# A change to a kernel

A Trainium2 kernel in Tile. Each change is traced through the code before it is run; then its result is given, and at the end why.

## The inputs

From the reference program:

~~~python
D_MODEL = 1024
BATCH = 1
SEQ = 512
DEPTH = 1
HEAD_DIM = 64
MEM_LEN = 256
GRID_W = 64
NA_HEADS = D_MODEL // (2 * HEAD_DIM)
NA_WIN_ROWS = 8
NA_WIN_COLS = 16
DIL_PAIRS = ((128, 1), (512, 4), (2048, 16))
DIL_GROUPS = len(DIL_PAIRS)
DIL_HEADS_PER_GROUP = D_MODEL // (4 * HEAD_DIM)
DIL_HEADS = DIL_GROUPS * DIL_HEADS_PER_GROUP
DIL_BLOCK = 128
MEM_HEADS = 4
T5_BUCKETS = 32
T5_MAX_DIST = 1024
N_GROUPS = 4
EXPERTS_PER_GROUP = 8
N_EXPERTS = N_GROUPS * EXPERTS_PER_GROUP
TOP_K = 2
D_EXPERT = D_MODEL // 2
MOE_BLOCK = 256
EPS = 1e-6
NEG_INF = -1e30
NA_W = NA_HEADS * HEAD_DIM
DIL_W = DIL_HEADS * HEAD_DIM
DIL_OUT_W = DIL_HEADS_PER_GROUP * HEAD_DIM
MEM_W = MEM_HEADS * HEAD_DIM
IN_COLS = 3 * NA_W + 3 * DIL_W + MEM_W
MIX_W = NA_W + DIL_OUT_W + MEM_W
IN_SPLITS = (NA_W, 2 * NA_W, 3 * NA_W, 3 * NA_W + DIL_W, 3 * NA_W + 2 * DIL_W, 3 * NA_W + 3 * DIL_W)
kernel_name = 'hybrid_natten_dilated_memory_hmoe_encoder'
_drawn_inputs = setup_inputs
def setup_inputs(seed: int = 0) -> dict:
    key = jax.random.key(seed)
    ks = jax.random.split(key, 18)
    f32 = jnp.float32
    def nrm(k, shape, sc):
        return jax.random.normal(k, shape, f32) * sc
    L = DEPTH
    return {
        'x': nrm(ks[0], (BATCH, SEQ, D_MODEL), 1.0),
        'mem': nrm(ks[1], (BATCH, MEM_LEN, D_MODEL), 1.0),
        'g_mix': 1.0 + nrm(ks[2], (L, D_MODEL), 0.02),
        'w_in': nrm(ks[3], (L, D_MODEL, IN_COLS), D_MODEL ** -0.5),
        'qk_gain': 1.0 + nrm(ks[4], (L, 3, 2, HEAD_DIM), 0.02),
        'na_rpb': nrm(ks[5], (L, NA_HEADS, 2 * NA_WIN_ROWS - 1, 2 * NA_WIN_COLS - 1), 0.1),
        't5_table': nrm(ks[6], (T5_BUCKETS, DIL_HEADS), 0.1),
        'g_mem': 1.0 + nrm(ks[7], (L, D_MODEL), 0.02),
        'w_mem_kv': nrm(ks[8], (L, D_MODEL, 2 * MEM_W), D_MODEL ** -0.5),
        'w_out': nrm(ks[9], (L, MIX_W, D_MODEL), MIX_W ** -0.5),
        'g_ffn': 1.0 + nrm(ks[10], (L, D_MODEL), 0.02),
        'w_r1': nrm(ks[11], (L, D_MODEL, N_GROUPS), D_MODEL ** -0.5),
        'b_r1': nrm(ks[12], (L, N_GROUPS), 0.01),
        'w_r2': nrm(ks[13], (L, D_MODEL, N_EXPERTS), D_MODEL ** -0.5),
        'b_r2': nrm(ks[14], (L, N_EXPERTS), 0.01),
        'w1': nrm(ks[15], (L, N_EXPERTS, D_MODEL, D_EXPERT), D_MODEL ** -0.5),
        'w3': nrm(ks[16], (L, N_EXPERTS, D_MODEL, D_EXPERT), D_MODEL ** -0.5),
        'w2': nrm(ks[17], (L, N_EXPERTS, D_EXPERT, D_MODEL), D_EXPERT ** -0.5),
    }
def setup_inputs(seed=0):
    import zlib
    import numpy as np
    out = dict(_drawn_inputs(seed))
    spreads = {}
    factors = {'g_mix': 3.76,
     'qk_gain': 4.464,
     'na_rpb': 2.933,
     't5_table': 3.163,
     'g_mem': 8.0,
     'b_r1': 23.648,
     'b_r2': 31.448,
     'g_ffn': 8.0}
    for name, (base, spread) in spreads.items():
        noise = np.random.default_rng([zlib.crc32(name.encode()), seed]).standard_normal(out[name].shape)
        drawn = base * np.exp(spread * noise) if base else spread * noise
        out[name] = jnp.asarray(drawn.astype(out[name].dtype))
    for name, factor in factors.items():
        out[name] = (out[name] * factor).astype(out[name].dtype)
    return out
~~~

## The kernel

This version passes the check below. Parts that the changes do not touch are left out, as marked.

~~~python
import math
from contextlib import ExitStack
import numpy as np
import concourse.bass as bass
import concourse.tile as tile
from concourse import mybir
from concourse.act_sets import SETS
from concourse.masks import make_identity
from concourse._compat import with_exitstack
F32 = mybir.dt.float32
F32R = mybir.dt.float32r
BF16 = mybir.dt.bfloat16
# ... lines 13 to 17 left out
PS = bass.MemoryType.PSUM
DR = bass.MemoryType.DRAM
P = 128
S = 512
D = 1024
KT = D // P
M = 256
NE = 32
NPAIR = 16
CAP = 64
FAR = 1024
# ... lines 29 to 35 stand in the diff
QA, KA, VA, QD, KD, VD, QM = 0, 512, 1024, 1536, 2304, 3072, 3840
@with_exitstack
def tile_encoder(ctx: ExitStack, tc, x, mem, g_mix, g_mem, g_ffk, w_in, w_kv, w_out, gains,
                 na_tab, dil_tab, w_r, b_r, w1, w3, w2, out):
    nc = tc.nc
    V = nc.vector
# ... lines 42 to 48 stand in the diff
        return cst.tile([P, 4, n], F32, name=name, tag="x", padded_shape=[P, 4, D])
    rk = ctx.enter_context(tc.tile_pool(name="rk", bufs=1))
    big = ctx.enter_context(tc.tile_pool(name="big", bufs=1))
    BUFS = {"q": 1, "g": 2, "h": 4, "b": 1, "m": 2, "k0": 1, "k1": 1, "k2": 1, "va": 1}
    x_sb = xtile("x_sb")
    gx = cst.tile([P, KT], F32, name="gx")
    gm = cst.tile([P, KT], F32, name="gm")
    gfk = cst.tile([P, 2, KT], F32, name="gfk")
    gn = cst.tile([P, 6], F32, name="gn")
# ... lines 58 to 63 left out
    ident = cst.tile([P, P], F32, name="ident")
    make_identity(nc, ident)
    keep = ExitStack()
    r1 = keep.enter_context(tc.tile_pool(name="r1", bufs=1))
    def granule(kind, name, dt=F32):
        return big.tile([P, 4, 512], dt, name=name, tag=kind, bufs=BUFS[kind])
# ... lines 70 to 72 left out
    for tag, n in (("kvm", 4), ("qTm", 4), ("dtmp", 2), ("vt", 2), ("vt", 2)):
        r3.tile([P, n * 256], F32, name="place", tag=tag, bufs=2 if tag == "vt" else 1)
    r2 = att_stack.enter_context(tc.tile_pool(name="r2", bufs=1, side="right"))
    for tag, n, bufs in (("sq", 256, 1), ("pr", 512, 4), ("dst", 96, 2), ("rst", 16, 2), ("nat", 32, 2), ("mrg", 48, 2),
                         ("al", 16, 1), ("acl", 16, 2), ("rw", 12, 5), ("st", 8, 6)):
        for _ in range(bufs):
            r2.tile([P, n], F32, name="place", tag=tag, bufs=bufs)
    wr = r2.tile([P, KT, 36], F32, name="wr")
    br = r2.tile([P, 36], F32, name="br")
    lg = r2.tile([P, 4, 36], F32, name="lgt")
    for tag, n, bufs in (("raw", 256, 4), ("pT", 512, 2)):
        for _ in range(bufs):
            r2.tile([P, n], F32, name="place", tag=tag, bufs=bufs)
# ... lines 86 to 105 left out
    def start(q):
        if q and q[0][0]():
            g = q.pop(0)[1]
            active.append(g)
# ... lines 110 to 116 left out
    def phase():
        for g in sorted(active, key=lambda g: urgency.get(g, 5)):
            advance(g)
    def join(g):
        active.append(g)
# ... lines 122 to 134 left out
    def rstd_ops(st):
        return [
            ("V", 0.07, lambda: V.tensor_scalar(st[:, 1], st[:, 0], 1.0 / D, EPS, op0=ALU.mult, op1=ALU.add)),
            ("A", 0.1, lambda: nc.scalar.activation(st[:, 2], st[:, 1], AF.Ln)),
            ("A", 0.1, lambda: nc.scalar.activation(st[:, 2], st[:, 2], AF.Exp, scale=-0.5)),
            ("V", 0.07, lambda: V.tensor_mul(st[:, 3], st[:, 2], st[:, 2])),
            ("V", 0.07, lambda: V.tensor_mul(st[:, 3], st[:, 3], st[:, 1])),
            ("V", 0.07, lambda: V.tensor_scalar(st[:, 3], st[:, 3], -0.5, 1.5, op0=ALU.mult, op1=ALU.add)),
            ("V", 0.07, lambda: V.tensor_mul(st[:, 3], st[:, 3], st[:, 2])),
        ]
    def rstd_end(st):
        for _, _, op in rstd_ops(st):
# ... lines 147 to 149 left out
    first_w = granule("q", "wq", F32R)
    for tag in [f"mix{a}{c}" for a in range(3) for c in "hl"] + [f"w{i}" for i in range(4, 2 * NW)] + ["mix3h", "mix3l"]:
        r1.tile([P, 512], F32R, name="place", tag=tag)
# ... lines 153 to 160 left out
    def halves(src, dst, eng=None):
        nc.scalar.activation(dst[0], src, AF.Copy)
# ... lines 163 to 165 left out
    class Group:
        def __init__(self, src, col, post, order="nat", steps=4, rows=None, dims=False):
            self.src, self.col, self.post, self.order, self.steps, self.dims = src, col, post, order, steps, dims
            self.left, self.rows = steps, hT if rows is None else rows
# ... lines 170 to 173 left out
        def load(self, parts=1):
            self.raw = granule("g", "wc").rearrange("p a (b c) -> p (a b) c", c=2 * P)
            src = self.src[:, self.col:self.col + 2 * P].rearrange("(k p) c -> p k c", p=P)
            for i in range(0, KT, KT // parts):
                ks = slice(i, i + KT // parts)
                nc.sync.dma_start(self.raw[:, ks], src[:, ks])
        def split(self, q, eng=None):
            s = self.raw[:, 2 * q:2 * q + 2]
            h, l = halves(s, pieces(2 * P), eng)
            for k in range(2):
                self.hi.append(h[:, k])
                self.lo.append(l[:, k])
        def tokens(self, a):
            if self.order == "rot":
                return [slice(a * P - 64, a * P + 64)] if a else [slice(0, 64), slice(S - 64, S)]
            return [slice(a * P, (a + 1) * P)]
        def products(self, a):
            if not self.dims:
                p = bank("pj", 2, "pj")
                for n, tok in enumerate(self.tokens(a)):
                    for k in range(KT):
                        amid.pop((a, k), lambda: None)()
                        th, tl = self.rows["h"][k][:, tok], self.rows["l"][k][:, tok]
# ... lines 197 to 199 left out
                        nc.tensor.matmul(o, tl, self.hi[k], start=False, stop=(k == KT - 1))
                return self.post(self, a, p)
            b, half = a // 2, a % 2
            if half == 0:
                self.p = bank("pj", 2, "pj")
            for k in range(4 * half, 4 * half + 4):
                h, l = self.hi[k][:, b * P:(b + 1) * P], self.lo[k][:, b * P:(b + 1) * P]
                th, tl = self.rows["h"][k], self.rows["l"][k]
                nc.tensor.matmul(self.p, h, th, start=(k == 0), stop=False)
                nc.tensor.matmul(self.p, h, tl, start=False, stop=False)
                nc.tensor.matmul(self.p, l, th, start=False, stop=(k == KT - 1))
            return self.post(self, b, self.p) if half else None
# ... lines 212 to 229 left out
    def qk_post(g, a, p, gi, order, rot, fac, dst):
# ... lines 231 to 237 left out
        nc.scalar.activation(raw.rearrange("p h d -> p (h d)"), p[:, 0:2 * P], AF.Copy)
# ... lines 239 to 241 left out
        V.tensor_scalar(w[:, 0], w[:, 0], rr(a), EPS, op0=ALU.mult, op1=ALU.add)
# ... lines 243 to 245 left out
        nc.scalar.activation(w[:, 1], w[:, 1], AF.Exp, scale=-0.5)
# ... lines 247 to 250 left out
        V.tensor_scalar(w[:, 2], w[:, 2], -0.5, 1.5, op0=ALU.mult, op1=ALU.add)
        V.scalar_tensor_tensor(w[:, 2], w[:, 2], r(a), w[:, 1], op0=ALU.mult, op1=ALU.mult)
        V.tensor_tensor(raw, raw, w[:, 2].unsqueeze(2).to_broadcast([P, 4, 64]), op=ALU.mult)
# ... lines 254 to 256 left out
        for hp in range(2):
            nc.tensor.transpose(q[:, hp * P:(hp + 1) * P], raw[:, 2 * hp:2 * hp + 2].rearrange("p h d -> p (h d)"), ident)
        yield 2
        for hp in range(2):
            for d, s in places(dst[:, hp], q[:, hp * P:(hp + 1) * P], a, order, rot):
                nc.scalar.activation(d, s, AF.Copy, scale=gn[:, gi:gi + 1])
        g.left -= 1
    def v_post(g, a, p, fac, dst):
        yield
        yield 1
        nc.scalar.activation(dst, p[:, 0:2 * P], AF.Copy, scale=fac(a))
        g.left -= 1
    def v_edge(g, p):
        yield
        yield 1
        nc.scalar.activation(box_v["d"][0:64, 0, 0:256], p[0:64, 0:256], AF.Copy, scale=fac[0:64, 0, 0, 0:1])
        nc.scalar.activation(box_v["e"][0:64], p[0:64, 256:512].rearrange("p (h d) -> p h d", h=2), AF.Copy,
                             scale=fac[0:64, 2, 0, 0:1])
        g.left -= 1
    def v_turn(g, b, p, order, fac, dst):
        yield
        yield 0
        vt = r3.tile([P, S], F32, name="vt", tag="vt", bufs=2)
        if order == "cls":
            nc.scalar.activation(vt.rearrange("p (j s) -> p s j", j=4), by_tok(p), AF.Copy)
        else:
            d, s = by_col(vt), by_row(p)
            nc.scalar.activation(d[:, :, 8:64], s[:, :, 0:56], AF.Copy)
            nc.scalar.activation(d[:, :, 0:8], s[:, :, 56:64], AF.Copy)
# ... lines 286 to 290 left out
        for i in range(4):
            nc.tensor.transpose(q[:, i * P:(i + 1) * P], vt[:, i * P:(i + 1) * P], ident)
        yield
        V.tensor_tensor(dst, q.rearrange("p (i c) -> p i c", c=P),
                        fac.unsqueeze(2).to_broadcast([P, 4, P]), op=ALU.mult)
        g.left -= 2
    def logits(qT, kT, q0, ks):
        lg = [bank(f"lg{j}", 1, f"lg{j}") for j in range(2)]
        for k0, n, c0 in ks:
            for j in range(2):
                nc.tensor.matmul(lg[j][:, c0:c0 + n], qT[j * 64:(j + 1) * 64, q0:q0 + P],
                                 kT[j * 64:(j + 1) * 64, k0:k0 + n], start=True, stop=True)
        return lg
    def softmax(lg, bias, lo, hi, pr, st, fill=True):
# ... lines 305 to 318 left out
    def transpose_p(pr, cs):
        q = pt("pT")
        for j in range(2):
            for n, (c, w) in enumerate(cs):
                o = (j * len(cs) + n) * P
                nc.tensor.transpose(q[:w, o:o + P], pr[:, j, c:c + w], ident)
# ... lines 325 to 349 left out
        return r2.tile([P, 2, 256], F32, name=name, tag="pr", bufs=NPR)
# ... lines 351 to 353 left out
    def mix_tiles(k):
        t = granule("m", "mixm", F32R)
        for i in range(2):
            mixh[k // 2 * 2 + i], mixl[k // 2 * 2 + i] = t[:, 2 * i], t[:, 2 * i + 1]
    def mix_store(k, src, a=None):
# ... lines 359 to 366 left out
        nc.scalar.activation(h, src, AF.Copy)
        V.tensor_sub(l, src, h)
    def unit(g, place, a, qT, kT, ks, bias, lo, hi, v, vready, after, last, then=None):
# ... lines 370 to 372 left out
        pr = ptile("pr")
# ... lines 374 to 392 left out
        place = slice(place * P, (place + 1) * P)
        pv(acc[:, place], sv, v, chunks(hi))
        yield
        after(acc, place)
        if last:
            turn[0] += 1
    dt = granule("b", "dt")
    qTd, kTd = {}, {}
    dil = {}
    def dil_unit(hp, g, i, left):
        yield from lg_wait(0, 1)
        if g == 0:
# ... lines 405 to 408 left out
            if hp == 0:
                if i == 0:
                    dil["p"] = granule("m", "dp0")
# ... lines 412 to 438 left out
    def dil_merge(hp, box):
# ... lines 440 to 448 left out
        for j in range(4):
            nc.tensor.transpose(q[0:8, j * P:(j + 1) * P], cl[:, j].rearrange("p g h w -> p (g h w)"), ident)
# ... lines 451 to 456 left out
        for i in range(4):
            nc.tensor.transpose(q[:, i * 8:(i + 1) * 8], row[:, i], ident[0:8, 0:8])
# ... lines 459 to 483 left out
        for i in range(4):
            nc.tensor.transpose(q[0:4, i * P:(i + 1) * P], al[:, i], ident)
# ... lines 486 to 491 left out
        for j in range(4):
            nc.tensor.transpose(q[:, j * 4:(j + 1) * 4], row2[:, j], ident[0:4, 0:4])
# ... lines 494 to 496 left out
        box.append((w, acl))
    def dil_pv(hp, g, i, box, turn_of, vready):
# ... lines 499 to 505 left out
        else:
            pr = dil[hp, 1, i]
            V.tensor_mul(pr, pr, acl[:, i].unsqueeze(3).to_broadcast([P, 2, 2, P]))
# ... lines 509 to 515 left out
        else:
            q = pt("pT")
            for n in range(4):
                nc.tensor.transpose(q[:, n * P:(n + 1) * P], pr[:, n // 2, n % 2], ident)
# ... lines 520 to 535 left out
        if i == 3 and g == 1:
            tmp = r3.tile([P, 512], F32, name="dtmp", tag="dtmp", bufs=1)
            nc.scalar.activation(by_tok(tmp).rearrange("p s j -> p j s"), acc.rearrange("p (j s) -> p j s", j=4), AF.Copy)
# ... lines 539 to 548 left out
    def qk_tile(base, key):
        kind = (base in (QA, KA), key)
        if kind not in qk_pairs:
            qk_pairs[kind] = granule(f"k{key}", "qk")
        i = 2 * (base in (KA, KD))
        return qk_pairs[kind][:, i:i + 2]
    hTg = {c: [granule("h", f"hT{c}{j}", F32R) for j in range(2)] for c in "hl"}
    hT = {c: [g[:, k, :] for g in hTg[c] for k in range(4)] for c in "hl"}
    mT2 = {c: [r1.tile([P, 2, M], F32R, name=f"mT{c}{q}", tag=f"mix{q}{c}") for q in range(4)] for c in "hl"}
    mT = {c: [mT2[c][k // 2][:, k % 2, :] for k in range(KT)] for c in "hl"}
# ... lines 559 to 562 left out
    def qk(base, gi, order, rot, dd, key):
        def post(g, a, p):
            if key not in dd:
                dd[key] = qk_tile(base, key)
                if base == QA:
# ... lines 568 to 570 left out
        return Group(w_in, base + key * 256, post)
# ... lines 572 to 578 left out
    def mem_q(g, a, p):
        if "q" not in mm:
            mm["q"] = r3.tile([P, 2, S], F32, name="qTm", tag="qTm")
        return qk_post(g, a, p, 4, "col", False, facs(0), mm["q"])
    def dil_v(w):
        def post(g, a, p):
            if "d" not in box_v:
                t = xtile("vd")
                box_v["d"], box_v["row"], box_v["e"] = t[:, :, 0:768], t[:, :, 768:768 + P], t[:, 0:2, 768 + P:D]
# ... lines 588 to 593 left out
    def na_v(n):
        def post(g, b, p):
            if "a" not in box_v:
                box_v["a"] = granule("va", "va")
# ... lines 598 to 602 left out
    km, vm = Group(w_kv, 0, mem_k, steps=2, rows=mT), Group(w_kv, M, mem_v, steps=2, rows=mT)
# ... lines 604 to 615 left out
    def dil_logits(hp, g):
        for i in range(4):
            soft_q.append((lambda: gk[2 * g].done and (g == 1 or hp == 0 or turn[0] > TM[1]), dil_unit(hp, g, i, left[hp])))
    def mem_unit(hp, a):
        yield from unit(TM[hp], a, a, mm["q"][:, hp], mm["kv"][:, 0, hp], [(0, M, 0)], None, 0, M,
                        lambda c, j: mm["kv"][:, 1, c, (2 * hp + j) * 64:(2 * hp + j + 1) * 64], lambda: vm.done,
                        lambda acc, place: mix_store(6 + hp, acc) if a == 3 else None, a == 3)
# ... lines 623 to 625 left out
    for hp in range(2):
        for a in range(4):
            soft_q.append((lambda: qm.done and km.done and room(), mem_unit(hp, a)))
    dil_logits(1, 0)
    for hp in range(2):
        dil_logits(hp, 1)
        out_q.append((lambda hp=hp: left[hp][0] == 0, dil_merge(hp, boxes[hp])))
        for g in (1, 0):
            for i in range(4):
                out_q.append((lambda hp=hp: bool(boxes[hp]),
# ... lines 636 to 638 left out
    def na_prefetch(n):
        if n < len(na_order) and n not in nab:
            hp, a = na_order[n]
            lo, hi = NA_KEYS[a]
            if not nab:
                box_v["b"] = rk.tile([P, 2, 2, 256], F32, name="nab", tag="G")
# ... lines 645 to 647 left out
    def na_unit(n, hp, a):
        lo, hi = NA_KEYS[a]
        ks = [(384, 128, 0), (0, 64, 128)] if a == 3 else [(128 * a + lo, hi - lo, lo)]
        def after(acc, place):
            mix_store(hp, acc[:, place], a)
            if hp == 3:
                done_last.append(a)
# ... lines 655 to 658 left out
    for n, (hp, a) in enumerate(na_order):
        soft_q.append((lambda hp=hp: ak[hp // 2].done and room(), na_unit(n, hp, a)))
    st = r2.tile([P, 4, 4], F32, name="rst", tag="rst", bufs=2)
    def rows_turn(a):
        q = [bank(f"lg{j}", 1, "rT") if a % 2 else pt("rT") for j in range(2)]
        for k in range(KT):
            nc.tensor.transpose(q[k // 4][:, k % 4 * P:(k % 4 + 1) * P], x_sb[:, a, k * P:(k + 1) * P], ident)
        return q
    def rows_split(a, q, *others):
        others = list(others) + [lambda: None] * 4
        ts = []
        for j in range(2):
            t = r2.tile([P, 2, 256], F32, name="rt", tag="pr", bufs=NPR).rearrange("p a (b c) -> p (a b) c", c=P)
            V.tensor_tensor(t, q[j].rearrange("p (b c) -> p b c", c=P), gx[:, 4 * j:4 * j + 4].unsqueeze(2).to_broadcast([P, 4, P]),
                            op=ALU.mult)
            ts.append(t)
        hl = [[hTg[p][j][:, :, a * P:(a + 1) * P] for p in "hl"] for j in range(2)]
        for j in range(2):
            nc.scalar.activation(hl[j][0], ts[j], AF.Copy)
# ... lines 678 to 681 left out
    def rows_squares(a):
        junk = r2.tile([P, D], BF16, name="junk", tag="pT", bufs=2)
        if a >= 2:
            V.tensor_tensor_reduce(junk, x_sb[:, a], x_sb[:, a], 1.0, 0.0, ALU.mult, ALU.add, st[:, 0, a:a + 1])
        else:
            nc.scalar.activation(junk, x_sb[:, a], AF.Square, accum_out=st[:, 0, a:a + 1])
    rdr = drp.tile([S], F32, name="rdr")
    def fac_now():
        V.tensor_copy(fac[:, 0, 0], rstd_end(st))
        factor(0)
        rows_ready.append(True)
    def rows_late():
# ... lines 694 to 708 left out
        for _ in range(4):
# ... lines 710 to 716 left out
    def factor(n):
        V.scalar_tensor_tensor(fac[:, n, 1], fac[:, n, 0], 1.0 / 64, fac[:, n, 0], op0=ALU.mult, op1=ALU.mult)
    mem_sb = granule("m", "mem_sb")
    ms = [[mem_sb[:, 2 * a + f] for f in range(2)] for a in range(2)]
    def mem_rows():
        for _ in range(3):
# ... lines 723 to 725 left out
        sm = r2.tile([P, 4, 4], F32, name="rst", tag="rst", bufs=2)
# ... lines 727 to 730 left out
        for k in range(0, KT, 2):
# ... lines 732 to 734 left out
            for j in range(2):
                for a in range(2):
                    nc.tensor.transpose(q[:, (2 * j + a) * P:(2 * j + a + 1) * P],
                                        ms[a][(k + j) // 4][:, (k + j) % 4 * P:((k + j) % 4 + 1) * P], ident)
            yield
            for j in range(2):
                s = q[:, j * M:(j + 1) * M]
                nc.scalar.activation(mT["h"][k + j], s, AF.Copy, scale=gm[:, k + j:k + j + 1])
                V.scalar_tensor_tensor(mT["l"][k + j], s, gm[:, k + j:k + j + 1], mT["h"][k + j], op0=ALU.mult, op1=ALU.subtract)
            if k == 2:
                V.tensor_add(sm[:, 0, 0:2], sm[:, 0, 0:2], sm[:, 0, 2:4])
                V.tensor_copy(fac[:, 4, 0, 0:2], rstd_end(sm[:, :, 0:2]))
                V.scalar_tensor_tensor(fac[:, 4, 1, 0:2], fac[:, 4, 0, 0:2], 1.0 / 64, fac[:, 4, 0, 0:2], op0=ALU.mult, op1=ALU.mult)
    def consts_late():
# ... lines 749 to 756 left out
        V.tensor_tensor(wr, wr, gfk[:, 1].unsqueeze(2).to_broadcast([P, KT, 36]), op=ALU.mult)
    def load_x(*rows, n=1):
        for a in rows:
            for c in range(0, D, D // n):
                nc.sync.dma_start(x_sb[:, a, c:c + D // n], x[a * P:(a + 1) * P, c:c + D // n])
    q = pt("warm")
    for k in range(14):
        nc.tensor.transpose(q[:, k % 4 * P:(k % 4 + 1) * P], ident, ident)
# ... lines 765 to 774 left out
    groups[0].split(0)
    def split_rest():
        groups[0].split(2, V)
        groups[0].split(3)
    rows_split(0, q, lambda: groups[0].split(1), *([lambda: None] * 2), split_rest)
# ... lines 780 to 788 left out
    def load_wo(n, hk):
        t = granule("g", "wo")
# ... lines 791 to 800 left out
    def load_w(count=1):
        for _ in range(count):
# ... lines 803 to 808 left out
            kind = RING[n % len(RING)]
            if kind in BUFS:
                t = granule(kind, f"w{w}_{e}_{q}")
            else:
                t = rings[kind].tile([P, 4, 512], F32, name=f"w{w}_{e}_{q}", tag="ring" + kind, bufs=RING.count(kind))
            wt[pr, w, q, h] = t
            if w == 1 and pr == NPAIR - 1 and q == 1:
                for k in (0, 2) if h else ():
                    for i in range(2):
                        nc.sync.dma_start(wt[pr, w, q, i][:, k:k + 2], w3[pr + 16 * i].rearrange("(p k) c -> p k c", k=KT)[:, 4 + k:6 + k, :])
            elif w < 2:
                nc.sync.dma_start(t, (w1, w3)[w][e].rearrange("(p k) c -> p k c", k=KT)[:, 4 * q:4 * q + 4, :])
# ... lines 821 to 837 left out
    for n, g in enumerate(groups):
        for a in range(g.steps):
            def products():
                post = g.products(a)
                if post:
                    active.append(post)
            def before():
# ... lines 845 to 847 left out
                for q in qs:
                    if g is groups[-1]:
                        wo_split(0, 4 + q)
                    else:
                        groups[n + 1].split(q)
                if a == g.steps - 1:
                    loads.pop(0)()
                if n == 5 and a == 0:
                    active.append(consts_late())
            step(products, before)
    for k in (2, 3, 0, 1):
        wo_big[k] = granule("h", "wob", F32R)
    def x_rows(dram, a, n=D):
        return bass.AP(tensor=dram.tensor, offset=dram.offset + 16 * a * D, ap=[[D, 16], [64 * D, 8], [1, n]])
# ... lines 862 to 868 left out
    x1 = xtile("x1")
    for a in range(4):
        nc.scalar.dma_start(x1[:, a], x_rows(x, a))
    def small(name, shape, dt=F32):
        return rk.tile(shape, dt, name=name)
    iota = small("iota", [P, P])
    pos1 = small("pos1", [P, 4])
    down = small("down", [P, 4])
    ones = small("ones", [P, P], BF16)
    upper = small("upper", [P, P], BF16)
    onef = small("onef", [P, 1])
    rst = small("rst", [P, 4, 4])
    sqs = small("sqs", [P, 4, 2])
    O = small("O", [P, 2, 4, NE], BF16)
    places_ = small("places", [P, P])
    eid = small("eid", [P, NE])
    half = small("half", [P, NE], BF16)
    mb = small("mb", [P, 4, NE], BF16)
    rank = small("rank", [P, 4, NE])
    gt = small("gt", [P, 2, 4])
    at = small("at", [P, 4])
    nc.gpsimd.iota(iota, pattern=[[1, P]], base=1, channel_multiplier=0, allow_small_or_imprecise_dtypes=True)
    spread = places_.rearrange("p (h b o j i) -> p h o b j i", h=2, b=2, o=2, j=8)
    for h in range(2):
        for o in range(2):
            nc.gpsimd.iota(spread[:, h, o], pattern=[[16, 2], [1, 8], [(32, -32)[o], 2]], base=1 + h * FAR + o * 40, channel_multiplier=0,
                           allow_small_or_imprecise_dtypes=True)
    nc.gpsimd.iota(eid, pattern=[[1, NE]], base=0, channel_multiplier=0, allow_small_or_imprecise_dtypes=True)
    nc.gpsimd.memset(half[:, 0:16], 0.0)
    nc.gpsimd.memset(half[:, 16:32], FAR / P)
    nc.gpsimd.iota(pos1, pattern=[[P, 4]], base=1, channel_multiplier=1, allow_small_or_imprecise_dtypes=True)
    nc.gpsimd.iota(down, pattern=[[-1, 4]], base=4, channel_multiplier=0, allow_small_or_imprecise_dtypes=True)
    nc.gpsimd.memset(ones, 1.0)
    nc.gpsimd.memset(onef, 1.0)
# ... lines 903 to 909 stand in the diff
            self.eng, self.dur, self.fn, self.deps, self.users = eng, dur, fn, [d for d in deps if d], []
            for d in self.deps:
                d.users.append(self)
            self.start, self.way = None, None
    tasks, block = [], [0]
    def task(eng, dur, fn, *deps):
        tasks.append(Task(eng, dur, fn, deps))
        return tasks[-1]
    def run_tasks():
        LAT = {"P": 0.15, "V": 0.13, "A": 0.2, "G": 0.15}
# ... lines 920 to 926 left out
        while left:
# ... lines 928 to 934 left out
            _, t, at = best
            t.start, end[t] = at, at + t.dur
            free[t.eng] = at + t.dur
            left.remove(t)
            order.append(t)
        for t in order:
            t.fn()
    wop_order = ((0, 1), (0, 0), (1, 1), (2, 1), (3, 1), (1, 0), (2, 0), (3, 0))
    NF = 3
# ... lines 944 to 950 stand in the diff
            V.tensor_add(sl, sl, p)
        def square(a, n):
            junk = r3.tile([P, 512], BF16, name="junk", tag="dtmp", bufs=1)
            nc.scalar.activation(junk, x1[:, a, n * 512:(n + 1) * 512], AF.Square, accum_out=sqs[:, a, n:n + 1])
        def rows(a):
            st = {}
            def turn_x(n):
                st["q", n] = bank("pt", NPT, "tTp")
                for k in range(4):
                    c = n * 512 + k * P
                    nc.tensor.transpose(st["q", n][:, k * P:(k + 1) * P], x1[:, a, c:c + P], ident)
            def copy(n):
                if "tT" not in st:
                    st["tT"] = r3.tile([P, 2, 512], F32, name="tT", tag=("qTm", "kvm")[a % 2])
                nc.scalar.activation(st["tT"][:, n], st["q", n], AF.Copy)
# ... lines 966 to 972 left out
            for n in (1, 0):
                t = task("P", 0.46, lambda n=n: turn_x(n), x_done.get((a, n)), *pt_free[-NPT:][:1] if len(pt_free) >= NPT else ())
                c = task("A", 0.57, lambda n=n: copy(n), t, rl_done.get(a - 2))
                pt_free.append(c)
                rl = task("P", 0.95, lambda n=n: logits_x(n), c, rl, *free_lg.get(a - 2, ()))
            rl_done[a] = rl
            s = rst[:, :, a:a + 1]
            r = s[:, 3]
            w = [task("V", 0.07, lambda: V.tensor_add(s[:, 0], sqs[:, a, 0:1], sqs[:, a, 1:2]), sq_done.get((a, 0)), sq_done.get((a, 1)))]
            for eng, dur, f in rstd_ops(s):
# ... lines 983 to 997 stand in the diff
            def temp(*shape):
                n = used[0]
                used[0] += math.prod(shape)
                s = slice(n, used[0])
                return lambda: st["scr"][:, s].rearrange("p (k e) -> p k e", k=shape[0]) if len(shape) == 2 else st["scr"][:, s]
            d4, bias, ge, mm, d, fm, ps_, ix = temp(4), temp(4), temp(4), temp(16), temp(NE), temp(NE), temp(2), temp(2)
            C, Cg, best, where = temp(2, 16), temp(2, 16), temp(8), temp(8)
            G4, FL, o, g = lg[:, a, 0:4], lg[:, a, 4:36], O[:, :, a], gt[:, :, a]
            def m(i):
                return mm()[:, i:i + 1]
            def v(dur, fn, *deps):
                return task("V", dur, fn, *deps)
# ... lines 1010 to 1013 left out
            t = v(0.15, lambda: V.scalar_tensor_tensor(d4(), G4, m(0), down, op0=ALU.is_equal, op1=ALU.mult), t0)
            t = v(0.1, lambda: V.tensor_reduce(m(1), d4(), axis=AX.X, op=ALU.max), t)
            t = v(0.07, lambda: V.tensor_scalar(bias(), d4(), m(1), NEG, op0=ALU.not_equal, op1=ALU.mult), t)
            t = v(0.11, lambda: V.tensor_tensor(fm().rearrange("p (g e) -> p g e", g=4), FL.rearrange("p (g e) -> p g e", g=4),
                                                bias().unsqueeze(2).to_broadcast([P, 4, 8]), op=ALU.add), t)
# ... lines 1019 to 1022 left out
            def rank_mm():
                st["q"] = bank(f"lg{a % 2}", 1, "rk")[:, 0:NE]
                nc.tensor.matmul(st["q"], ones, half, start=True, stop=False)
# ... lines 1026 to 1029 left out
            rk_ = task("P", 0.15, rank_mm, lgt, o0, o1, *[mb_done[b] for b in range(a)])
            mb_done[a] = v(0.1, lambda: V.tensor_add(mb[:, a], o[:, 0], o[:, 1]), o0, o1)
            t = v(0.14, lambda: V.tensor_mul(d(), mb[:, a], st["q"]), mb_done[a], rk_)
            t = v(0.1, lambda: V.tensor_add(at[:, a:a + 1], d()[:, 0:1], d()[:, 16:17]), t)
            def slots():
                if not Gs:
                    Gs.append(G_tile())
                V.tensor_scalar(Gs[0][:, a], places_, at[:, a:a + 1], None, op0=ALU.is_equal)
            G_last.append(v(0.2, slots, t))
            ge_ = v(0.07, lambda: V.tensor_scalar(ge(), G4, m(0), None, op0=ALU.subtract), t0)
            ge_ = task("A", 0.2, lambda: nc.scalar.activation(ge(), ge(), AF.Exp, accum_out=m(8)), ge_)
            e_ = v(0.07, lambda: V.tensor_sub(m(6), best()[:, 1:2], best()[:, 0:1]), best_)
            e_ = task("A", 0.1, lambda: nc.scalar.activation(m(6), m(6), AF.Exp), e_)
            g0 = v(0.1, lambda: V.tensor_scalar(g[:, 0:1], m(6), 1.0, m(8), op0=ALU.add, op1=ALU.mult), e_, ge_)
            g0 = v(0.07, lambda: V.reciprocal(g[:, 0:1], g[:, 0:1]), g0)
            g1 = v(0.07, lambda: V.tensor_mul(g[:, 1:2], g[:, 0:1], m(6)), g0)
            E, eng, slow = (V, "V", 1) if a in ON_DVE else (nc.gpsimd, "G", 2)
            def e(dur, fn, *deps):
                return task(eng, dur * slow, fn, *deps)
            c_ = e(0.1, lambda: E.tensor_add(C(), o[:, :, 0:16], o[:, :, 16:32]), o0, o1)
            def v0():
                t = (r3, r2)[a // 2].tile([P, S], F32R, name="val", tag=("vt", "pT")[a // 2], bufs=2)
                st["A"], st["v"] = t[:, 0:256].rearrange("p (k s) -> p k s", k=2), t[:, 256:352].rearrange("p (k v e) -> p k v e", k=2, v=3)
                E.tensor_scalar(st["v"][:, :, 0], C(), pos1[:, a:a + 1], None, op0=ALU.mult)
            v_ = e(0.17, v0, c_)
            vg = e(0.1, lambda: E.tensor_mul(Cg(), C(), g.unsqueeze(2).to_broadcast([P, 2, 16])), c_, g1)
            v1 = e(0.08, lambda: E.tensor_copy(st["v"][:, :, 1], Cg()), vg, v_)
            v2 = e(0.1, lambda: E.tensor_sub(st["v"][:, :, 2], Cg(), st["v"][:, :, 1]), v1)
            rc = task("A", 0.2, lambda: nc.scalar.activation(rank[:, a], st["q"], AF.Copy), rk_)
            t = [v(0.11, lambda k=k: V.tensor_tensor_reduce((d, fm)[k](), o[:, k], st["q"], 1.0, 0.0, ALU.mult, ALU.add, ps_()[:, k:k + 1]), rk_, t)
                 for k in range(2)]
            free_lg[a] = (*t, rc)
            A_ = [e(0.24, lambda k=k: E.tensor_scalar(st["A"][:, k], places_, ps_()[:, k:k + 1], None, op0=ALU.is_equal), t[k], v_) for k in range(2)]
            def first_gather():
# ... lines 1064 to 1072 stand in the diff
                for k in range(2):
                    nc.tensor.matmul(tb[0][:, 0:48], st["A"][:, k], st["v"][:, k].rearrange("p v e -> p (v e)"),
                                     start=(a == 0 and k == 0), stop=(a == 3 and k == 1))
            tb_done[a] = task("P", 0.1, table, A_[1], A_[0], v2, tb_done.get(a - 1))
        for a, n in LISTED:
            block[0] = a
            def mm(a=a, n=n):
                wo_products(a, n, (0, 1, 2, 3))
                parts[a, n] = pos[n]
            p = task("P", 2.75, mm, *wop_prev[-2:-1], *last_p)
            last_p[:] = [p]
            x_done[a, n] = task("V", 0.67, lambda a=a, n=n: add_x(a, n, parts[a, n]), p)
            wop_prev.append(x_done[a, n])
            sq_done[a, n] = task("A", 0.8, lambda a=a, n=n: square(a, n), x_done[a, n])
        G_last = []
# ... lines 1088 to 1093 stand in the diff
    tab = small("tab", [P, 32])
    slot = small("slot", [P, 4, 16])
    gate = small("gate", [P, 16])
    tb = [None]
    def wo_post(a, n, p, last):
        yield 6
        sl = x1[:, a, n * 512:(n + 1) * 512]
        V.tensor_add(sl, sl, p)
        if last:
# ... lines 1103 to 1137 left out
    until(lambda: not active)
    assert not soft_q and not out_q
    route()
    keep.close()
    moe = ExitStack()
    ring_ = moe.enter_context(tc.tile_pool(name="ringd", bufs=1, reuse_waits="tile"))
    for kind in "dejk":
        rings[kind] = ring_
        ring_.tile([P, 4, 512], F32, name="place", tag="ring" + kind)
# ... lines 1147 to 1155 stand in the diff
        xT = wk_.tile([P, 4, P], F32, name="xT", tag="xT", bufs=4)
        V.tensor_tensor(xT, q, gfk[:, 0, 4 * half:4 * half + 4].unsqueeze(2).to_broadcast([P, 4, P]), op=ALU.mult)
        return xT
    xT = [scale_x(first_x[0].rearrange("p (k s) -> p k s", k=4), 0)]
    none = small("none", [P, 16])
    V.tensor_scalar(none, tb[0][:, 0:16], 0.0, 4096.0, op0=ALU.is_equal, op1=ALU.mult)
# ... lines 1162 to 1168 stand in the diff
        if pr < NPAIR:
            nc.gpsimd.indirect_dma_start(out=rows_in[pr % 2], out_offset=None, in_=xd,
                                         in_offset=bass.IndirectOffsetOnAxis(ap=where_[:, pr:pr + 1], axis=0),
                                         bounds_check=S - 1, oob_is_err=False)
    for pr in range(2):
        rows_load(pr)
    for a in range(4):
        V.tensor_scalar(slot[:, a], tb[0][:, 0:16], float(a * P), None, op0=ALU.subtract)
    V.tensor_copy(tab, tb[0][:, 16:48])
    V.tensor_add(gate, tab[:, 0:16], tab[:, 16:32])
    ps_stack.close()
    ps2 = moe.enter_context(tc.tile_pool(name="ps2", bufs=1, space=PS, reuse_waits="tile"))
    def trp(name):
        return ps2.tile([P, 4, P], F32, name=name, tag="ct", bufs=5)
    def one_hot(pr):
        ot = ots[:, pr % 2]
        V.tensor_tensor(ot, iota.unsqueeze(1).to_broadcast([P, 4, P]), slot[:, :, pr:pr + 1].to_broadcast([P, 4, P]), op=ALU.is_equal)
        return ot
    def turn_rows(pr, halves=range(2)):
        nxt = []
# ... lines 1189 to 1196 stand in the diff
        return ps2.tile([P, F], F32, name=f"h{w}", tag="hy", bufs=3)
    def up_half(pr, w, q, p):
        for k in range(4 * q, 4 * q + 4):
            for h in range(2):
                nc.tensor.matmul(p[h * 64:(h + 1) * 64, :], xT[k // 4][:, k % 4, h * 64:(h + 1) * 64], wt[pr, w, q, h][:, k % 4, :],
                                 start=(k == 0), stop=(k == KT - 1), skip_group_check=True)
            if k % 4 == 3:
                load_w(2)
    def up(pr, w):
# ... lines 1206 to 1209 left out
    def combine(pr, c0, n, ot, yh, yl):
        def chunks():
            for a in range(4):
# ... lines 1213 to 1215 left out
                sl = x1[:, a, c0:c0 + n]
                V.tensor_add(sl, sl, c)
        return chunks
    ovi = small("ovi", [1, 1], I32)
    ovp = small("ovp", [P, 1])
    def leftover():
        wkb = wk_.tile([P, 2, 4, NE], F32, name="wkb", tag="uT", bufs=1, padded_shape=[P, 4, 4, NE])
        for h in range(2):
            V.tensor_scalar(rank[:, :, 16 * h:16 * h + 16], rank[:, :, 16 * h:16 * h + 16], float(CAP + h * FAR), None, op0=ALU.is_gt)
        V.tensor_mul(wkb, O, rank.unsqueeze(1).to_broadcast([P, 2, 4, NE]))
        V.tensor_mul(wkb, wkb, gt.unsqueeze(3).to_broadcast([P, 2, 4, NE]))
# ... lines 1227 to 1236 left out
    p_first = []
    def gate_half(pr):
        if pr:
            p1 = up(pr, 0)
        else:
            p1 = up_tile(0)
            p_first.append(up_tile(1))
            up_half(0, 0, 0, p1)
            up_half(0, 1, 0, p_first[0])
# ... lines 1246 to 1252 stand in the diff
        while pr == NPAIR - 1 and between:
            between.pop(0)()
        if pr:
            p3 = up(pr, 1)
# ... lines 1257 to 1263 stand in the diff
        for f in range(4):
            nc.tensor.transpose(t[:, f, :], u[:, f::4], ident)
        uT = wk_.tile([P, 4, P], F32, name="uT", tag="uT", bufs=1)
        nc.scalar.activation(uT, t, AF.Copy)
        while between:
            between.pop(0)()
        return uT
    def expert_out(pr, uT):
        ot = one_hot(pr)
        ys = [ps2.tile([P, 512], F32, name="y", tag="hy", bufs=3) for _ in range(2)]
        for q in range(2):
            for n, y in enumerate(ys):
                for f in range(2 * q, 2 * q + 2):
                    for h in range(2):
                        nc.tensor.matmul(y[h * 64:(h + 1) * 64, :], uT[:, f, h * 64:(h + 1) * 64],
                                         rows_of(wt[pr, 2, q, h])[:, f % 2, n * 512:(n + 1) * 512],
                                         start=(f == 0), stop=(f == 3), skip_group_check=True)
                if q:
                    yh, yl = [wk_.tile([P, 512], F32R, name="y" + c, tag="y" + c, bufs=2) for c in "hl"]
                    nc.scalar.activation(yh, y, AF.Copy, scale=gate[:, pr:pr + 1])
                    V.scalar_tensor_tensor(yl, y, gate[:, pr:pr + 1], yh, op0=ALU.mult, op1=ALU.subtract)
                    between.append(combine(pr, n * 512, 512, ot, yh, yl))
            load_w(2)
    def last_out(pr, uT):
        ot = one_hot(pr)
        yt, y2 = {}, {}
        def products(c0, n, fs):
            if c0 not in yt:
                yt[c0] = ps2.tile([P, 512], F32, name="y", tag="hy", bufs=3)[:, 0:n]
            for f in fs:
                for h in range(2):
                    nc.tensor.matmul(yt[c0][h * 64:(h + 1) * 64, :], uT[:, f, h * 64:(h + 1) * 64],
                                     wt[pr, 2, c0 // 512, h][:, f, c0 % 512:c0 % 512 + n],
                                     start=(f == 0), stop=(f == 3), skip_group_check=True)
        def gated(c0, n):
            yh, yl = [wk_.tile([P, 512], F32R, name="y" + c, tag="xT" if c0 else "y" + c, bufs=4 if c0 else 2)[:, 0:n] for c in "hl"]
            nc.scalar.activation(yh, yt[c0], AF.Copy, scale=gate[:, pr:pr + 1])
            V.scalar_tensor_tensor(yl, yt[c0], gate[:, pr:pr + 1], yh, op0=ALU.mult, op1=ALU.subtract)
# ... lines 1302 to 1305 left out
        def store(c, c0, a):
            sl = x1[:, a, c0:c0 + 512]
            V.tensor_add(sl, sl, c)
            (nc.sync, nc.scalar)[a % 2 if c0 else 0].dma_start(x_rows(out[:, c0:c0 + 512], a, 512), sl)
        def first(*blocks):
            for a in blocks:
                c = ps2.tile([P, 512], F32, name="c", tag="ct", bufs=5)
                spread_out(c, 0, 512, a)
                store(c, 0, a)
# ... lines 1315 to 1324 left out
        for c0 in (512, 768):
            for a in range(4):
                spread_out(cs[a][:, c0 - 512:c0 - 256], c0, 256, a)
                if c0 == 768:
                    store(cs[a], 512, a)
    for pr in range(NPAIR - 1):
        uT = hidden(pr, gate_half(pr))
        expert_out(pr, uT)
# ... lines 1333 to 1339 left out
    flag = nc.values_load(ovi[0:1, 0:1], min_val=0, max_val=2 * S)
    with tc.If(flag > 0):
        with tc.tile_pool(name="ov", bufs=1) as ov, tc.tile_pool(name="ovps", bufs=1, space=PS) as ovs:
            with tc.For_i(0, NE) as e:
                ws = []
                for w, (src, kk) in enumerate(((w1, KT), (w3, KT), (w2, 4))):
                    t = ov.tile([P, kk, KT * 512 // kk], F32, name=f"ow{w}")
                    nc.sync.dma_start(t, src[bass.ds(e, 1)].rearrange("o (p k) c -> p (o k) c", k=kk) if w < 2
                                      else src[bass.ds(e, 1)].rearrange("o (k p) c -> p (o k) c", p=P))
                    ws.append(t)
# ... lines 1350 to 1363 stand in the diff
                        p = ovs.tile([P, F], F32, name=f"ovh{w}")
                        for k in range(KT):
                            nc.tensor.matmul(p, tT[:, k], ws[w][:, k], start=(k == 0), stop=(k == KT - 1))
                        hp.append(p)
                    u = ov.tile([P, F], F32, name="ovu")
                    nc.scalar.activation(u, hp[0], AF.Silu)
                    V.tensor_mul(u, u, hp[1])
                    uT = ov.tile([P, 4, P], F32, name="ovuT")
                    for f in range(4):
                        q = ovs.tile([P, P], F32, name="ovq1")
                        nc.tensor.transpose(q, u[:, f * P:(f + 1) * P], ident)
                        V.tensor_copy(uT[:, f], q)
                    for n in range(2):
                        y = ovs.tile([P, 512], F32, name="ovy")
                        for f in range(4):
                            nc.tensor.matmul(y, uT[:, f], ws[2][:, f, n * 512:(n + 1) * 512], start=(f == 0), stop=(f == 3))
                        V.scalar_tensor_tensor(o[:, n * 512:(n + 1) * 512], y, gv, o[:, n * 512:(n + 1) * 512],
                                               op0=ALU.mult, op1=ALU.add)
                    nc.sync.dma_start(x_rows(out, a), o)
def _tables(na_rpb, t5_table):
# ... lines 1384 to 1386 left out
    rp = np.concatenate([na_rpb.reshape(8, 15 * 31), np.full((8, 1), neg, np.float32)], axis=1)
    parts = []
    for a, kc0, nk in ((0, 0, 23), (1, 8, 31), (3, 40, 24)):
# ... lines 1390 to 1395 left out
        parts.append(np.where(ok, ix, 465))
# ... lines 1397 to 1402 left out
    tp = np.concatenate([t5_table, np.full((1, 12), neg, np.float32)], axis=0)
# ... lines 1404 to 1411 left out
def _layout(inp):
# ... lines 1413 to 1415 left out
    d = {
        "x": a["x"][0], "mem": a["mem"][0],
        "g_mix": a["g_mix"][0].reshape(KT, P).T, "g_mem": a["g_mem"][0].reshape(KT, P).T, "g_ffk": np.stack([a["g_ffn"][0].reshape(P, KT), a["g_ffn"][0].reshape(KT, P).T], axis=1),
# ... lines 1419 to 1425 left out
def kernel(**inputs):
# ... lines 1427 to 1432 left out
    for name, v in lay.items():
        arrays[f"in_{name}_dram"] = v
        args.append(nc.dram_tensor(f"in_{name}_dram", v.shape, mybir.dt.from_np(v.dtype), kind="ExternalInput").ap())
    args.append(nc.dram_tensor("out_0_dram", (S, D), F32, kind="ExternalOutput").ap())
# ... lines 1437 to 1439 left out
    return r.results[0]["out_0_dram"].reshape(1, S, D)
~~~

## The check

Each version is built for the chip and then run in the instruction-level simulator with its race detector on. The run must end, and the outputs must be finite and agree with the reference within bounds. A version can fail by a data race, a semaphore race, a deadlock, NaN or inf, wrong values, a read of memory that it has not written, or a refusal by the build. The simulator fills memory that was never written with NaN and refuses most reads of bytes that still belong to an earlier tile. Tile gives a tile its slot at its first write; tiles of one tag take their slots in the order in which the code first writes them, while other ready work may be reordered; a deadlock over slots is found when the kernel is built. The race detector takes semaphore waits and drains, with what follows from them, as order. Queue order serves between TensorE's matmuls and transposes, except in the row-tile case below; on another engine it does not order a compute instruction's write after an earlier compute instruction's read, whatever the distance. It also counts as data races, when nothing orders them, two engines on one PSUM bank and 32-partition quadrant, reads included; two matmuls from different row tiles of one tiling mode into one bank and quadrant; and two Pool instructions in which different Q7 cores both read or both write the same 16 partitions, the cores being counted from each operand's start partition. A wait on an engine's compute instruction covers its earlier compute instructions. Most reads of SBUF or PSUM bytes last written under another tensor's name are refused, padding included.

## Change 1, to the kernel above

~~~diff
--- before.py
+++ after.py
@@ -29,7 +29,8 @@
 F = 512
 EPS = 1e-6
 NEG = -1e30
-RING = "w b q k2 k1 h h g g v f m m h h d e j k k0 va".split()
+XW = 1032
+RING = "w b q k2 k1 h h g g k0 va v f m m h h d e j k".split()
 LN_EXP = [s.name for s in SETS].index("natural_log_exp_and_others")
 NA_KEYS = ((64, 248), (0, 248), (0, 248), (0, 192))
 NA_COL = (0, 184, 184, 432)
@@ -42,7 +43,7 @@
     cst = ctx.enter_context(tc.tile_pool(name="cst", bufs=1))
     drp = ctx.enter_context(tc.tile_pool(name="drp", bufs=1, space=DR))
     gov = drp.tile([S, NE], F32, name="gov")
-    xd = drp.tile([S, D], F32, name="xd")
+    xd = drp.tile([S, XW], F32, name="xd")
     man = ExitStack()
     man.enter_context(tc.manual_schedule())
     def xtile(name, n=D):
@@ -903,7 +904,7 @@
     V.tensor_scalar(upper, iota, pos1[:, 0:1], None, op0=ALU.is_ge)
     def G_tile():
         return rk.tile([P, 4, P], F32, name="G", tag="G", padded_shape=[P, 8, P])
-    xr, xr2, Gs, first_x = [], [], [], []
+    Gs, first_x = [], []
     class Task:
         def __init__(self, eng, dur, fn, deps):
             self.block = block[0]
@@ -944,7 +945,7 @@
     FIRST, LISTED = wop_order[:NF], wop_order[NF:]
     LEAD = 1.0
     def route():
-        x_done, sq_done, lgt_done, free_lg, tb_done, pt_free, rl_done, mb_done, wop_prev, f_done = {}, {}, {}, {}, {}, [], {}, {}, [], {}
+        x_done, sq_done, lgt_done, free_lg, tb_done, pt_free, rl_done, mb_done, wop_prev, r_dones = {}, {}, {}, {}, {}, [], {}, {}, [], []
         parts, last_p, x_got = {}, [], {}
         def add_x(a, n, p):
             sl = x1[:, a, n * 512:(n + 1) * 512]
@@ -983,15 +984,10 @@
                 w.append(task(eng, dur, f, w[-1]))
             r_done = w[-1]
             lgt = task("V", 0.17, lambda: V.scalar_tensor_tensor(lg[:, a], st["l"][:, 0:36], r, br, op0=ALU.mult, op1=ALU.add), rl, r_done)
-            def full():
-                if a % 2 == 0:
-                    xr2.append(granule(("k0", "va")[a // 2], "xr"))
-                xr.append(xr2[a // 2][:, 2 * (a % 2):2 * (a % 2) + 2].rearrange("p a b -> p (a b)"))
-                nc.scalar.activation(xr[a], x1[:, a], AF.Copy, scale=r)
             def store():
-                nc.gpsimd.dma_start(xd[a * P:(a + 1) * P], xr[a])
-            f_done[a] = task("A", 1.1, full, r_done, f_done.get(a - 1))
-            task("G", 1.0, store, f_done[a])
+                nc.gpsimd.dma_start(xd[a * P:(a + 1) * P, 0:D], x1[:, a])
+            task("G", 1.0, store, x_done.get((a, 0)), x_done.get((a, 1)))
+            r_dones.append(r_done)
             choose(a, lgt)
         def choose(a, lgt):
             st, used = {}, [0]
@@ -1064,9 +1060,9 @@
                 if a == 0:
                     first_x.append(bank("pj", 2, "xq"))
                 for k in range(4):
-                    nc.tensor.matmul(first_x[0][:, k * P:(k + 1) * P], xr[a][:, k::KT], Gs[0][:, a],
+                    nc.tensor.matmul(first_x[0][:, k * P:(k + 1) * P], x1[:, a, k::KT], Gs[0][:, a],
                                      start=(a == 0 and k == 0), stop=(a == 3), skip_group_check=True)
-            x_got[a] = task("P", 0.9, first_gather, G_last[-1], f_done[a], x_got.get(a - 1), last_p[0], x_done[LISTED[-2]])
+            x_got[a] = task("P", 0.9, first_gather, G_last[-1], x_done.get((a, 0)), x_done.get((a, 1)), x_got.get(a - 1), last_p[0], x_done[LISTED[-2]])
             def table():
                 if a == 0:
                     tb[0] = bank("pv", 1, "tb")
@@ -1088,6 +1084,7 @@
         for a in range(4):
             block[0] = a
             rows(a)
+        task("G", 1.0, lambda: nc.gpsimd.dma_start(xd.rearrange("(a p) c -> p a c", p=P)[:, :, D:D + 1], rst[:, 3].unsqueeze(2)), *r_dones)
         task("P", 3.0, lambda: None, x_got[3])
         run_tasks()
     ON_DVE = (3,)
@@ -1147,9 +1144,9 @@
     att_stack.close()
     wk_ = moe.enter_context(tc.tile_pool(name="wk", bufs=1, side="right", reuse_waits="tile"))
     rings["v"] = rings["f"] = wk_
-    for tag, n, bufs in (("u", 2, 1), ("ringf", 8, 1), ("ringv", 8, 1), ("xT", 2, 4), ("rows", 4, 2), ("uT", 2, 1)):
+    for tag, n, bufs in (("u", 2, 1), ("ringf", 8, 1), ("ringv", 8, 1), ("xT", 2, 4), ("rows", XW / 256, 2), ("uT", 2, 1)):
         for _ in range(bufs):
-            wk_.tile([P, n * 256], F32, name="place", tag=tag, bufs=bufs)
+            wk_.tile([P, int(n * 256)], F32, name="place", tag=tag, bufs=bufs)
     load_w(12)
     ots = rk.tile([P, 2, 4, P], F32R, name="ot", tag="G")
     def scale_x(q, half):
@@ -1162,7 +1159,8 @@
     V.scalar_tensor_tensor(none, tb[0][:, 0:16], -1.0, none, op0=ALU.add, op1=ALU.add)
     where_ = small("where", [P, 16], U32)
     V.tensor_copy(where_, none)
-    rows_in = [wk_.tile([P, D], F32, name="rows", tag="rows", bufs=2) for _ in range(2)][::-1]
+    rows_in = [wk_.tile([P, XW], F32, name="rows", tag="rows", bufs=2) for _ in range(2)][::-1]
+    rs = small("rs", [P, 2])
     def rows_load(pr):
         if pr < 2:
             nc.gpsimd.memset(rows_in[pr], 0.0)
@@ -1189,8 +1187,9 @@
         for half in halves:
             q = trp("xTp")
             for k in range(4):
-                nc.tensor.transpose(q[:, k], rows_in[pr % 2][:, 4 * half + k::KT], ident)
+                nc.tensor.transpose(q[:, k], rows_in[pr % 2][:, 4 * half + k:D:KT], ident)
             nxt.append(scale_x(q, half))
+        nc.scalar.activation(rs[:, pr % 2:pr % 2 + 1], rows_in[pr % 2][:, D:D + 1], AF.Copy)
         rows_load(pr + 2)
         return nxt
     def up_tile(w):
@@ -1246,7 +1245,7 @@
             xT.extend(turn_rows(0, (1,)))
             up_half(0, 0, 1, p1)
         u = wk_.tile([P, F], F32, name="u", tag="u", bufs=1)
-        nc.scalar.activation(u, p1, AF.Silu)
+        nc.scalar.activation(u, p1, AF.Silu, scale=rs[:, pr % 2:pr % 2 + 1])
         return u
     def hidden(pr, u):
         nonlocal xT
@@ -1257,7 +1256,7 @@
         else:
             p3 = p_first[0]
             up_half(0, 1, 1, p3)
-        V.tensor_mul(u, u, p3)
+        V.scalar_tensor_tensor(u, p3, rs[:, pr % 2:pr % 2 + 1], u, op0=ALU.mult, op1=ALU.mult)
         if pr + 1 < NPAIR:
             xT = turn_rows(pr + 1)
         t = trp("uTp")
@@ -1350,14 +1349,15 @@
                 for a in range(4):
                     gv = ov.tile([P, 1], F32, name="gv")
                     nc.sync.dma_start(gv, gov[a * P:(a + 1) * P, bass.ds(e, 1)])
-                    t = ov.tile([P, D], F32, name="ovt")
-                    nc.sync.dma_start(t, xd[a * P:(a + 1) * P])
+                    t = ov.tile([P, D + 1], F32, name="ovt")
+                    nc.sync.dma_start(t, xd[a * P:(a + 1) * P, 0:D + 1])
+                    V.tensor_scalar_mul(t[:, 0:D], t[:, 0:D], t[:, D:D + 1])
                     o = ov.tile([P, D], F32, name="ovo")
                     nc.sync.dma_start(o, x_rows(out, a))
                     tT = ov.tile([P, KT, P], F32, name="ovtT")
                     for k in range(KT):
                         q = ovs.tile([P, P], F32, name="ovq1")
-                        nc.tensor.transpose(q, t[:, k::KT], ident)
+                        nc.tensor.transpose(q, t[:, k:D:KT], ident)
                         V.tensor_scalar_mul(tT[:, k], q, gfk[:, 0, k:k + 1])
                     hp = []
                     for w in range(2):
~~~

### Trace

1. The diff, hunk by hunk.
- `XW = 1032`; `RING` moves "k0 va" from positions 18, 19 to 9, 10.
- DRAM tile `xd` grows from [512, 1024] to [512, 1032].
- `xr`, `xr2` go; `f_done` becomes `r_dones`.
- `full()` goes (ScalarE, granules of tags k0 and va); `store()` sends `x1[:, a]` to `xd[..., 0:D]`.
- `first_gather` takes `x1[:, a, k::KT]` as stationary operand into the "pj" bank.
- A new GpSimd DMA writes `rst[:, 3]` to column 1024 of `xd`.
- Tag "rows": placeholders and `rows_in` become 1032 wide; new tile `rs` [128, 2] in `rk`.
- `turn_rows` slices `:D:KT` and copies column 1024 into `rs`.
- Silu gets `scale=rs`; the product with `p3` becomes a `scalar_tensor_tensor` with `rs`.
- Overflow branch: `ovt` is 1025 wide and is scaled in place.

2. Who writes each column of `xd`? Columns 0 to 1023 come from four `store()` calls, rows 128a to 128a+127, a = 0 to 3. Column 1024 comes from the new DMA. `rst` is [128, 4, 4]; `s = rst[:, :, a:a + 1]` and `r = s[:, 3]` make `rst[p, 3, a]` the factor of `x1[p, a]`. The destination `"(a p) c -> p a c"` with `[:, :, D:D + 1]` is [128, 4, 1], element (p, a) at row 128a+p, which agrees with `store()`. Columns 1025 to 1031 have no writer in any printed line: 7 columns by 512 rows stay as the simulator's NaN fill.

3. Who reads those seven columns? `rows_load` is unchanged: `indirect_dma_start(out=rows_in[pr % 2], out_offset=None, in_=xd, ...)` on axis 0. `in_` is the whole of `xd` and `rows_in` is `[P, XW]`, so each gathered row is 1032 elements, 4128 bytes, of which the last 28 were never written. The index is `tb - 1`, plus 4096 where `tb` is 0; empty slots exceed `bounds_check=S - 1` and are skipped. With 512 tokens and two experts each, 1024 slot entries spread over 16 pairs, about 64 per pair, so `rows_load(0)` fetches real rows. The read of unwritten DRAM therefore happens on every schedule, first at `for pr in range(2): rows_load(pr)`. In the version before, `xd` was 1024 wide and fully written.

4. Do the NaN columns reach arithmetic? They land in `rows_in[..][:, 1025:1032]`. The transposes read `4 * half + k:D:KT`: for half 0, k 0, columns 0, 8, ..., 1016; for half 1, k 3, columns 7, ..., 1023; 128 each. The `rs` copy reads `D:D + 1`. The overflow load reads `0:D + 1`. No engine instruction touches columns 1025 to 1031, and the output does not depend on them. The only exposure is the DMA itself, which reads never-written bytes and carries NaN into SBUF. The check lists a read of unwritten memory as a failure; whether the simulator stops on a DMA source in DRAM is not settled by the printed lines, and the Trainium skill does not say.

5. Is the column DMA legal? It is issued from GpSimd, fp32 to fp32, no cast, SBUF source with partitions in dim 0. The last dim has one element, so 512 runs of 4 bytes, 32 per engine over 16 engines. The Trainium skill, "DMA: Bandwidth & Descriptors", states that such a pattern lowers to one descriptor per element; that is a cost, and 512 is a small count. Its bytes are disjoint from those of `store()`, and `*r_dones` places it after all four `rstd_ops` chains in program order.

6. Is `rs` written before each read, and does it hold the right pair? Pair 0: `turn_rows(0, (1,))` writes `rs[:, 0]` from `rows_in[0]`, then calls `rows_load(2)`; the Silu follows in `gate_half(0)`. `hidden(0)` reads `rs[:, 0]`, then `turn_rows(1)` writes `rs[:, 1]` and loads pair 3. Pair 1 reads column 1 twice, then `turn_rows(2)` overwrites column 0, whose last reader was `hidden(0)`. Pair 7 reads column 1, written by `turn_rows(7)` in `hidden(6)`. Pair 14 calls `turn_rows(15)`, and `rows_load(17)` is stopped by `pr < NPAIR`. The calls for pair 15 are left out. The copy stands before `rows_load(pr + 2)`, so Tile sees the read of `rows_in` ahead of the overwrite and supplies the wait.

7. Is the arithmetic the same? `p1` has slots on partitions, as `rows_in` does, so silu(r·p1)·(r·p3) equals the old result. For pair 0, half 0 comes from `first_gather` on unscaled `x1` and half 1 from unscaled rows of `xd`; both get r afterwards. Empty slots: `memset(rows_in[pr], 0.0)` covers all 1032 columns for pr 0 and 1, giving r = 0; later pairs keep a stale finite row with its own finite r. The new `scalar_tensor_tensor` has one PSUM input, `p3`, one SBUF input and an SBUF scalar, all from partition 0, which is legal.

8. Does moving reads onto `x1` open a race or change the values read? `store()` and `first_gather` depend on `x_done.get((a, n))`, which is None for the `FIRST` entries (0,1), (0,0), (1,1). Those adds belong to `wo_post`, finished by `until(lambda: not active)` ahead of `route()`. The later writer, `V.tensor_add(sl, sl, c)` in `combine`, comes after in program order, so Tile orders it behind the DMA's completion. The removed `full()` took with it the wait on r, which the unscaled data no longer needs. `x1[:, a, k::KT]` is fp32 [128, 128] in SBUF, as `xr` was.

9. Can the new `RING` order deadlock? Kinds keep their counts, 20 in all. `load_w(12)` may reach k0 and va, both with one buffer. Their earlier holders are the attention tiles `qk` and `va`, read for the last time before `route()`; `xr` no longer takes them. The slot-counting lines of `load_w` and its earlier calls are left out.

10. Space: tag "rows" grows 2 × 32 = 64 bytes per partition, and 4128 is a multiple of 32; `rs` adds one small tile. The total cannot be formed. `ovt` grows by one column, and its scalar column lies outside the written range `0:D`.

11. Weighing. Steps 5 to 10 close on printed lines, apart from the ring and space points that rest on omitted code. One fault is certain on every schedule: the gather in `rows_load(0)` reads 28 unwritten bytes of each fetched row of `xd`. The values stay unused, so a pass remains possible if the simulator lets the DMA carry the fill, and a NaN report is the other reading. The forecast is a stop at that gather as a read of memory never written.

Verdict before the run: it reads memory that it has not written, or goes out of bounds (chance of passing: 42 in 100).

### Result

The version produced NaN or inf.

~~~text
NonfiniteError: xd_61 has 406 nan elements, 0.6782945736434108% of the runs that the gather moves
~~~

## Trying a fix

Step 3 found this fault, resting on step 2. In the message, 406 is 58 × 7, and 58 × 1032 = 59856 elements gives its 0.678 percent. So 58 gathered rows of `xd` carried seven unwritten columns. `XW` must be exactly the columns written, `D + 1`.

~~~diff
--- before.py
+++ after.py
@@ -30,5 +30,5 @@
 EPS = 1e-6
 NEG = -1e30
-XW = 1032
+XW = D + 1
 RING = "w b q k2 k1 h h g g k0 va v f m m h h d e j k".split()
 LN_EXP = [s.name for s in SETS].index("natural_log_exp_and_others")
~~~

With `XW` 1025, the four stores and the column DMA write every element of `xd`, so the gather meets no fill. `XW / 256` is exact and its placeholder is 1025 wide, matching `rows_in`; padded to 32 bytes, the slot stays at 4128. The new risk is a row of 4100 bytes, which starts only 4-byte aligned in DRAM, legal for fp32. Later uses of `rs` and the overflow branch may hide another fault, but none shows in the printed lines. Chance of passing: 85 in 100.

The patched version passed the check.

The run confirms that 1025-wide rows reach no fill, and that the column DMA, `rs` and the scaling on `p1` and `p3` pass together; the patched version was not run on a chip. The patch removes the seven unwritten columns from the gather and adds no order. It changes no value that the printed code uses, so it quiets the check rather than mending an output. The "must" of the try is too strict: by the code, a wider row would also meet no fill if some write filled its padding before the gather. It gives up only the padding: a row of `xd` or `rows_in` is now 4100 bytes, no multiple of 32. It tests neither the new `RING` order nor the column DMA alone.

## Why change 1 failed

The deciding rule comes from the message: NaN in the runs that a gather moves stops the run, whether or not the values are used later. Before the change `xd` was `[S, D]` and `store()` wrote all of it, so the same whole-row gather was safe.

By the code only the checker objects: the printed readers of `rows_in` take `4 * half + k:D:KT` and `D:D + 1`.

The trace in hindsight. The forecast was right about cause and place, but not about the report: it expected "a read of memory never written", and the run reported NaN, which step 11 ranked as "the other reading". Steps 2 and 3 decided it. The doubt in step 4 is settled: the simulator stops at the gather although the columns stay unused.

Step 1, "positions 18, 19", is false: counted from 0, as its 9 and 10 are, they are 19 and 20. Step 9, "20 in all", is false: `RING` has 21 entries. Step 4, "No engine instruction touches columns 1025 to 1031", is too wide: the GpSimd `memset(rows_in[pr], 0.0)`, which step 7 itself names, writes them; no printed engine instruction reads them. Step 8 (adds in `wo_post`) and step 9 (last readers of k0 and va) rested in part on left-out lines; the patched version keeps both changes and passed.

To carry over. When a DRAM tile is widened with padding and an indirect gather takes the whole tile as its source, list the writer of every column of a row, since the gather moves the padding too.
